# A change to a kernel

A Trainium2 kernel in Tile. Each change is traced through the code before it is run; then its result is given, and at the end why.

## The inputs

From the reference program:

~~~python
D_MODEL = 1024
BATCH = 1
SEQ = 512
DEPTH = 2
N_META = 16
EPS = 1e-6
A_HEADS = 4
A_WIDTH = D_MODEL
A_HEAD_DIM = A_WIDTH // A_HEADS
A_CHUNK = 64
B_WIDTH = D_MODEL
B_BLOCKS = 8
B_BLOCK_DIM = B_WIDTH // B_BLOCKS
B_CONV = 4
LRU_C = 8.0
C_HEADS = D_MODEL // 128
C_QK_DIM = D_MODEL // (2 * C_HEADS)
C_V_DIM = 2 * C_QK_DIM
ROT_DIM = C_QK_DIM // 4
ROPE_THETA = 500000.0
Q_BLOCK = 128
D_FF = 4 * D_MODEL
N_AB = (DEPTH + 1) // 2
N_C = DEPTH // 2
AB_SPLITS = [A_WIDTH, A_WIDTH, A_WIDTH, A_WIDTH, A_HEADS, A_HEADS, B_WIDTH, B_WIDTH]
AB_IN = sum(AB_SPLITS)
C_SPLITS = [C_HEADS * 2 * C_QK_DIM, C_HEADS * 2 * C_QK_DIM, C_HEADS * C_V_DIM]
C_IN = sum(C_SPLITS)
kernel_name = "hybrid_mlstm_rglru_diffattn_trunk"
~~~

The reference program's inputs, by name, type and shape:

~~~text
x: float32 [1, 512, 1024]
meta_tokens: float32 [16, 1024]
norm_mix: float32 [2, 1024]
norm_mlp: float32 [2, 1024]
norm_final: float32 [1024]
ab_w_in: float32 [1, 1024, 6152]
ab_if_bias: float32 [1, 8]
mlstm_norm: float32 [1, 1024]
lru_conv_w: float32 [1, 4, 1024]
lru_conv_b: float32 [1, 1024]
lru_w_r: float32 [1, 8, 128, 128]
lru_b_r: float32 [1, 1024]
lru_w_i: float32 [1, 8, 128, 128]
lru_b_i: float32 [1, 1024]
lru_lambda: float32 [1, 1024]
ab_w_out: float32 [1, 2048, 1024]
c_w_in: float32 [1, 1024, 3072]
c_lambda: float32 [1, 4, 64]
c_subln: float32 [1, 128]
c_w_out: float32 [1, 1024, 1024]
mlp_w1: float32 [2, 1024, 4096]
mlp_w2: float32 [2, 4096, 1024]
~~~

## The kernel

This version passes the check below. Parts that the changes do not touch are left out, as marked.

~~~python
import functools
import math
from contextlib import ExitStack, nullcontext
import numpy as np
import concourse.bass as bass
from concourse import mybir
from concourse.masks import make_identity
F32 = mybir.dt.float32
F32R = mybir.dt.float32r
AF = mybir.ActivationFunctionType
ALU = mybir.AluOpType
AX = mybir.AxisListType
P = 128
T = 528
NM = 16
NR = 512
HV = 264
KB = 8
EPS = 1e-6
LAM_INIT = 0.8 - 0.6 * math.exp(-0.3)
SB = [(0, 128), (128, 128), (256, 96), (352, 96), (448, 80)]
COFF = [0, 528, 928, 1200, 1376]
CTOT = 1456
KBLK = [(0, 72), (72, 72), (144, 128), (272, 128), (400, 128)]
NEG = -(2.0 ** 100)
OUT_K = (range(0, 6), range(6, 8))
SLOTS = ("t2' s0 t1'", '', "s2 t3'", 's1', "o' t0 v", "f' s3")
U_HEAD = 0
U_GATE = 24
U_O = 25
U_LRU = 33
U_OUT0 = 49
U_MLP0 = 65
U_QKV = 129
U_OUT1 = 153
U_MLP1 = 161
N_UNIT = 225
PLAN = """
# ... lines 39 to 41 left out
R3 p1
""".split()
OUT_PUMP = 2
POOL_OPS = "Mm"
POOL_L = {5, 33, 43, 44, 52, 126, 161, 164}
N_S = 31
AHEAD = range(129, 161)
N_KZ = 3
LOAD1 = 9
BOOST = 568
PRI = "EORSdn"
C_NMIX0, C_NMIX1, C_NMLP0, C_NMLP1, C_NFIN, C_MN, C_CW, C_CB, C_BR, C_BI, C_LAM, C_SUB, C_IB, C_FB = (
    0, 8, 16, 24, 32, 40, 48, 80, 88, 96, 104, 112, 113, 114)
N_PK = 116
def unit_of(t):
    a = [int(c) for c in t[1:]]
    if t[0] == "q":
        return U_HEAD + 6 * a[0] + a[1]
    if t[0] == "e":
        return U_GATE
    if t[0] == "o":
        return U_O + a[0]
    return U_LRU + 4 * (a[0] // 2) + a[0] % 2 + (2 if t[0] == "g" else 0)
def trunk(tc, hT, wu, wri, pk, lv, rope, gf, out, probe=None):
    nc = tc.nc
    ctx = ExitStack()
    def dump(name, ap):
        if probe and name in probe:
            nc.sync.dma_start(out=probe[name], in_=ap)
    with ctx:
        cp = ctx.enter_context(tc.tile_pool(name="cp", bufs=1))
        wr = ctx.enter_context(tc.tile_pool(name="wr", bufs=2))
        wp = ctx.enter_context(tc.tile_pool(name="wp", bufs=3))
        big = ctx.enter_context(tc.tile_pool(name="big", bufs=1))
        mmp = ctx.enter_context(tc.tile_pool(name="mmp", bufs=4, space=bass.MemoryType.PSUM))
        axp = ctx.enter_context(tc.tile_pool(name="axp", bufs=4, space=bass.MemoryType.PSUM))
        dr = ctx.enter_context(tc.tile_pool(name="dr", bufs=1, space=bass.MemoryType.DRAM))
        def mmt(name):
            return mmp.tile([P, 512], F32, tag="mm", name=name)
        def axt(name):
            return axp.tile([P, 512], F32, tag="ax", name=name)
        def sc(name, dt=F32, w=T):
            return big.tile([P, T], dt, tag="s", name=name, bufs=N_S)
        def xt(name):
            hi = big.tile([P, T], F32R, tag="x", name=name + "h", bufs=32)
            lo = big.tile([P, T], F32R, tag="x", name=name + "l", bufs=32)
            return hi, lo
        def sub(eng, o, a, b):
            eng.tensor_tensor(out=o, in0=a, in1=b, op=ALU.subtract)
        def split(hl, src, sl=slice(0, T), eng=None):
            nc.scalar.copy(hl[0][:, sl], src)
            sub(eng or nc.vector, hl[1][:, sl], src, hl[0][:, sl].bitcast(F32))
        pkt = cp.tile([P, N_PK], F32, name="pkt")
        nc.sync.dma_start(out=pkt, in_=pk)
        ones = cp.tile([P, P], F32, name="ones")
        nc.vector.memset(ones, 1.0)
        epsc = cp.tile([P, 1], F32, name="epsc")
        nc.vector.memset(epsc, EPS)
        def pc(c, n=1, rows=P):
            return pkt[:rows, c:c + n]
        def pool_or_dve(step):
            return nc.gpsimd if step in POOL_OPS else nc.vector
        def soon():
            return tc.high_priority(offset=BOOST)
        def pri(group):
            return soon() if group in PRI else nullcontext()
        seq = list(range(N_UNIT))
        ready = []
        parts = [[dr.tile([P, 1024], F32, name=f"part{i}{p}") for p in "hl"] for i in AHEAD]
        seq[0:U_OUT0] = [unit_of(t) for t in PLAN if t[0] in "qeocg"]
        seq[U_OUT0:U_OUT0 + 16] = [U_OUT0 + (8 + i) % 16 for i in range(16)]
        state = {"next": 0, "use": 0}
        def emit_load():
            i = state["next"]
            u = seq[i]
            if i in AHEAD:
                wh, wl = (wp.tile([P, 1024], F32R, tag="w" + p, name=f"w{p}{i}") for p in "hl")
                for w, part in zip((wh, wl), parts[i - AHEAD[0]]):
                    nc.sync.dma_start(out=w.bitcast(F32), in_=part)
                ready.append((wh, wl))
                state["next"] += 1
                return
            raw = wr.tile([P, 1024], F32, tag="raw", name=f"raw{i}")
            nc.sync.dma_start(out=raw, in_=wu[u])
            if u >= N_UNIT - 8:
                wh, wl = (wp.tile([P, 1024], F32R, tag="wf" + p, name=f"w{p}{i}", bufs=8) for p in "hl")
            else:
                wh = wp.tile([P, 1024], F32R, tag="wh", name=f"wh{i}")
                wl = None if u == U_GATE else wp.tile([P, 1024], F32R, tag="wl", name=f"wl{i}")
            with soon():
                nc.scalar.copy(wh, raw)
                eng = nc.gpsimd if i in POOL_L else nc.vector
                if u == U_GATE:
                    hi, r = (a.rearrange("p (k c) -> p k c", k=KB) for a in (wh, raw))
                    sub(eng, hi[:, :, 64:100], r[:, :, 0:36], hi[:, :, 0:36].bitcast(F32))
                else:
                    sub(eng, wl, raw, wh.bitcast(F32))
            ready.append((wh, wl))
            state["next"] += 1
        ahead = list(AHEAD)
        made = []
        def make_ahead():
            while made:
                i, hl = made.pop(0)
                for w, part in zip(hl, parts[i - AHEAD[0]]):
                    nc.sync.dma_start(out=part, in_=w.bitcast(F32))
            if ahead:
                i = ahead.pop(0)
                raw = wr.tile([P, 1024], F32, tag="raw", name=f"rawa{i}")
                nc.sync.dma_start(out=raw, in_=wu[seq[i]])
                hl = [wp.tile([P, 1024], F32R, tag="wa" + p, name=f"wa{p}{i}", bufs=1) for p in "hl"]
                nc.scalar.copy(hl[0], raw)
                sub(nc.vector, hl[1], raw, hl[0].bitcast(F32))
                made.append((i, hl))
        def get_w(u):
            while state["next"] <= min(state["use"] + 2, len(seq) - 1):
                emit_load()
            assert seq[state["use"]] == u
            state["use"] += 1
            return ready.pop(0)
        def unit_mm(u, x, lo=0, n=T, mid=None):
            wh, wl = get_w(u)
            mid = mid or state.pop("mid", None)
            cuts = [(lo, n)] if n <= 512 else [(0, HV), (HV, HV)]
            ps = [mmt(f"mm{u}") for _ in cuts]
            for k in range(KB):
                if k == KB // 2 and mid:
                    mid()
                c = slice(k * P, (k + 1) * P)
                terms = [(wh, x[k][0]), (wh, x[k][1])] + ([(wl, x[k][0])] if wl is not None else [])
                for j, (w, xx) in enumerate(terms):
                    for p, (s, m) in zip(ps, cuts):
                        nc.tensor.matmul(p[:, :m], w[:, c], xx[:, s:s + m], start=(k == 0 and j == 0),
                                         stop=(k == KB - 1 and j == len(terms) - 1))
            return [(p[:, :m], slice(s, s + m)) for p, (s, m) in zip(ps, cuts)]
        queue = []
        def pump(n):
            for _ in range(min(n, len(queue))):
                queue.pop(0)()
        def mid_pump(n):
            state["mid"] = functools.partial(pump, n)
        def rsq_of(dst, v, fn, le=False, after=None, src=None):
            y = fn("rqy")
            if le:
                if le == 2:
                    with tc.issue_after(after.ins):
                        pl = nc.scalar.preload_act_table_set("natural_log_exp_and_others")
                    with tc.issue_after(pl.ins):
                        nc.scalar.activation(out=y, in_=v, func=AF.Ln)
                else:
                    nc.scalar.activation(out=y, in_=v, func=AF.Ln)
                nc.scalar.activation(out=y, in_=y, func=AF.Exp, scale=-0.5)
            else:
                p, scale = src or (v, 1.0)
                nc.scalar.activation(out=y, in_=p, func=AF.Abs_reciprocal_sqrt, bias=epsc if src else 0.0, scale=scale)
            a = fn("rqa")
            nc.scalar.activation(out=a, in_=y, func=AF.Square)
            nc.vector.scalar_tensor_tensor(out=a, in0=a, scalar=-0.5, in1=v, op0=ALU.mult, op1=ALU.mult)
            dst = y if dst is None else dst
            nc.vector.scalar_tensor_tensor(out=dst, in0=a, scalar=1.5, in1=y, op0=ALU.add, op1=ALU.mult)
            return dst
        def norm_x(h, gc, lo, tag, late=False):
            x = [xt(f"{tag}x{k}") for k in range(KB)]
            fin = []
            for k in range(KB):
                hk = h[:, k, lo:]
                fin_x = nc.scalar.activation(out=x[k][0][:, lo:], in_=hk, func=AF.Copy, scale=pc(gc + k))
                nc.vector.scalar_tensor_tensor(out=x[k][1][:, lo:], in0=hk, scalar=pc(gc + k),
                                               in1=x[k][0][:, lo:].bitcast(F32), op0=ALU.mult, op1=ALU.subtract)
                if not late:
                    norm_sq(h, lo, k, fin)
            return (x, fin_x) if late else (x, fin)
        def norm_sq(h, lo, k, fin):
            sq = sc("nsq")
            nc.scalar.activation(out=sq[:, lo:], in_=h[:, k, lo:], func=AF.Square)
            if k:
                nc.gpsimd.tensor_tensor(out=fin[0][:, lo:], in0=fin[0][:, lo:], in1=sq[:, lo:], op=ALU.add)
            else:
                fin.append(sq)
        def norm_r(terms, lo, tag, le=False):
            w = (T - lo) // 2
            ps = [axt("nps") for _ in range(2)]
            for b in range(2):
                nc.tensor.matmul(ps[b][:, :w], ones, terms[0][:, lo + b * w:lo + (b + 1) * w], start=True, stop=True)
            v = sc("nv")
            for b in range(2):
                idn = nc.scalar.activation(out=v[:, lo + b * w:lo + (b + 1) * w], in_=ps[b][:, :w], func=AF.Identity,
                                     bias=epsc, scale=1.0 / 1024)
            rstd = big.tile([P, T], F32, tag="rstd", name=tag + "rstd", bufs=2)
            rsq_of(rstd[:, lo:], v[:, lo:], lambda nm: sc(nm)[:, lo:], le=le, after=idn)
            return rstd, v
        def log1p_half(y, fn):
            d = fn("ld")
            nc.vector.tensor_scalar(out=d, in0=y, scalar1=2.0, scalar2=None, op0=ALU.add)
            z = fn("lz")
            nc.vector.reciprocal(out=z, in_=d)
            nc.vector.tensor_tensor(out=z, in0=y, in1=z, op=ALU.mult)
            nc.vector.tensor_tensor(out=d, in0=z, in1=z, op=ALU.mult)
            q = fn("lq")
            nc.vector.tensor_scalar(out=q, in0=d, scalar1=1.0 / 17, scalar2=None, op0=ALU.mult)
            for c in (15, 13, 11, 9, 7, 5, 3):
                nc.vector.scalar_tensor_tensor(out=q, in0=q, scalar=1.0 / c, in1=d, op0=ALU.add, op1=ALU.mult)
            nc.vector.scalar_tensor_tensor(out=q, in0=q, scalar=1.0, in1=z, op0=ALU.add, op1=ALU.mult)
            return q
        h0 = big.tile([P, KB, T], F32, tag="h", name="h0")
        emit_load()
        for k in range(KB):
            nc.sync.dma_start(out=h0[:, k, :], in_=hT[:, k, :])
            if k == LOAD1:
                emit_load()
        ident = cp.tile([P, P], F32, name="ident")
        make_identity(nc, ident)
        onesr = cp.tile([P, P], F32R, name="onesr")
        nc.vector.tensor_copy(out=onesr, in_=ones)
        sq0 = []
        x, last_x = norm_x(h0, C_NMIX0, 0, "a", late=True)
        rsT = cp.tile([P, 5], F32, name="rsT")
        ksc = cp.tile([P, 5], F32, name="ksc")
        aT = cp.tile([P, 5, 4], F32, name="aT")
        crow = dr.tile([4, CTOT + T], F32, name="crow")
        rrow, frow, lrow, arow = (dr.tile([n, T], F32, name=m) for m, n in
                                  (("rrow", 1), ("frow", 4), ("lrow", 4), ("arow", 4)))
        so, ya, yb = [None] * KB, [None] * KB, [None] * KB
        halves = [(0, 256), (256, 272)]
        rstd = v0 = None
        CROW = [(0, 0), (1, 0), (2, 0), (2, 272), (1, 400)]
        heads = {}
        def head(hd, i):
            w = heads.setdefault(hd, {})
            ps = unit_mm(U_HEAD + hd * 6 + i, x)
            if i < 4:
                hl_ = xt(f"qk{i}")
                with soon():
                    for p, t_ in ps:
                        nc.scalar.copy(hl_[0][:, t_], p)
                        sub(nc.vector, hl_[1][:, t_], p, hl_[0][:, t_].bitcast(F32))
                w[i] = hl_
            else:
                t = sc("vr")
                with soon():
                    for p, t_ in ps:
                        nc.scalar.copy(t[:, t_], p)
                w[i] = t
            if len(w) == 6:
# ... lines 286 to 288 left out
            def begin():
                st["cb"] = [sc(f"cb{i}") for i in range(3)]
                st["er"] = sc("erb")
                for J, (s0, sz) in enumerate(SB):
                    n = T - s0
                    nc.sync.dma_start(out=cb(J, P), in_=crow[hd:hd + 1, COFF[J]:COFF[J] + n].partition_broadcast(P))
                    dg = cb(J, sz)[:, :sz]
                    nc.gpsimd.affine_select(out=dg, in_=dg, pattern=[[1, sz]], compare_op=ALU.is_ge, fill=-1.0e30,
                                            base=0, channel_multiplier=-1)
                nc.sync.dma_start(out=st["er"], in_=crow[hd:hd + 1, CTOT:].partition_broadcast(P))
                st["v"] = [[sc(f"v{p}{i}", F32R) for i in range(3)] for p in "hl"]
            def cb(J, sz):
                i, o = CROW[J]
                return st["cb"][i][:sz, o:o + T - SB[J][0]]
            def vv(p, J, sz, b):
                o = (J % 2) * 256 + b * P
                return st["v"][p][J // 2][:sz, o:o + P]
            def vstep(J):
                s0, sz = SB[J]
                pv = axt("pv")
                o = (J % 2) * 256
                for b in range(2):
                    nc.tensor.transpose(pv[:sz, b * P:(b + 1) * P], vr[b][:, s0:s0 + sz], ident)
                th, tl = st["v"][0][J // 2][:sz, o:o + 256], st["v"][1][J // 2][:sz, o:o + 256]
                with pri("v"):
                    nc.scalar.activation(out=th, in_=pv[:sz, :256], func=AF.Copy, scale=rsT[:sz, J:J + 1])
                    nc.vector.scalar_tensor_tensor(out=tl, in0=pv[:sz, :256], scalar=rsT[:sz, J:J + 1],
                                                   in1=th.bitcast(F32), op0=ALU.mult, op1=ALU.subtract)
            def sd(p, J, sz):
                i, o = CROW[J]
                return st["sd"][p][i][:sz, o:o + T - SB[J][0]]
# ... lines 320 to 339 left out
            def acc_mm(ps, t0, tn, terms):
                todo = [(J, s0, sz) for J, (s0, sz) in enumerate(SB) if s0 < t0 + tn]
                cnt = len(todo) * len(terms)
                i = 0
                for (J, s0, sz) in todo:
                    a = max(s0, t0)
                    for (lw, p) in terms:
                        nc.tensor.matmul(ps[:, a - t0:tn], lw(J, sz), sd(p, J, sz)[:, a - s0:t0 + tn - s0],
                                         start=(i == 0), stop=(i == cnt - 1))
                        i += 1
            def nstep(b):
                if b == 0:
                    st["ns"] = [sc(f"ns{i}") for i in range(2)]
                ns = st["ns"][b]
                for (t0, tn) in halves:
                    pnum = axt("pnum")
                    acc_mm(pnum, t0, tn, [(lambda J, sz: vv(0, J, sz, b), 0), (lambda J, sz: vv(0, J, sz, b), 1),
                                          (lambda J, sz: vv(1, J, sz, b), 0)])
                    with pri("n"):
                        nc.vector.tensor_tensor(out=ns[:, t0:t0 + tn], in0=pnum[:, :tn],
                                                in1=so[hd * 2 + b][:, t0:t0 + tn], op=ALU.mult)
            def dstep():
                dn = st["dn"] = sc("dn")
                for (t0, tn) in halves:
                    pden = axt("pden")
                    acc_mm(pden, t0, tn, [(lambda J, sz: onesr[:sz, :], 0), (lambda J, sz: onesr[:sz, :], 1)])
                    nc.scalar.activation(out=dn[:, t0:t0 + tn], in_=pden[:, :tn], func=AF.Square, scale=math.sqrt(EPS))
                nc.vector.tensor_tensor(out=dn, in0=dn, in1=st["er"], op=ALU.max)
                sq = st["sq"] = [sc(f"sq{b}") for b in range(2)]
                for b in range(2):
                    nc.scalar.activation(out=sq[b], in_=st["ns"][b], func=AF.Square)
                pool_or_dve("s").tensor_tensor(out=sq[0], in0=sq[0], in1=sq[1], op=ALU.add)
# ... lines 372 to 409 left out
        def gate_a():
            fT = cp.tile([96, 22], F32, name="fT")
            lT = cp.tile([96, 22], F32, name="lT")
            spread = lambda r: r.rearrange("h t -> (h t)").rearrange("(p c) -> p c", p=96)
            nc.sync.dma_start(out=fT, in_=spread(frow))
            nc.scalar.activation(out=lT, in_=fT, func=AF.Abs)
            gt["exp"] = nc.scalar.activation(out=lT, in_=lT, func=AF.Exp, scale=-1.0)
            hl = log1p_half(lT, lambda nm: cp.tile([96, 22], F32, name=nm + "g"))
            nc.vector.tensor_scalar(out=fT, in0=fT, scalar1=0.0, scalar2=None, op0=ALU.min)
            nc.vector.scalar_tensor_tensor(out=lT, in0=hl, scalar=-2.0, in1=fT, op0=ALU.mult, op1=ALU.add)
            nc.sync.dma_start(out=spread(lrow), in_=lT)
# ... lines 421 to 443 left out
        def gate_c():
            nc.sync.dma_start(out=arow, in_=gt["ar"])
            for J, (s0, sz) in enumerate(SB):
                nc.sync.dma_start(out=aT[:sz, J, :], in_=arow[:, s0:s0 + sz].rearrange("h t -> t h"))
        def out_gate(c):
            ps = unit_mm(U_O + c, x)
            so[c] = sc("so")
            with soon():
                for p, t in ps:
                    nc.vector.tensor_tensor(out=so[c][:, t], in0=p, in1=rstd[:, t], op=ALU.mult)
            nc.scalar.activation(out=so[c], in_=so[c], func=AF.Sigmoid)
        sp = cp.tile([P, 8], F32, name="sp")
        spn = cp.tile([P, 8], F32, name="spn")
        def lru_consts():
            ta = cp.tile([P, 8], F32, name="ta")
            with tc.issue_after(gt["exp"].ins):
                nc.scalar.activation(out=ta, in_=pc(C_LAM, 8), func=AF.Abs)
            nc.scalar.activation(out=ta, in_=ta, func=AF.Exp, scale=-1.0)
            hl2 = log1p_half(ta, lambda nm: cp.tile([P, 8], F32, name=nm))
            nc.vector.tensor_scalar(out=ta, in0=pc(C_LAM, 8), scalar1=-1.0, scalar2=0.0, op0=ALU.mult, op1=ALU.max)
            nc.vector.scalar_tensor_tensor(out=ta, in0=hl2, scalar=2.0, in1=ta, op0=ALU.mult, op1=ALU.add)
            nc.vector.tensor_scalar(out=sp, in0=ta, scalar1=-8.0, scalar2=None, op0=ALU.mult)
            nc.vector.tensor_scalar(out=spn, in0=ta, scalar1=8.0, scalar2=None, op0=ALU.mult)
        GC0 = math.sqrt(2.0 / math.pi)
        lru = {}
        def conv_in(b):
            i, pr = b % 2, b // 2
            if ("gw", pr) not in lru:
                rawg = wr.tile([P, 512], F32, tag="rawg", name="rawg", bufs=1)
                nc.sync.dma_start(out=rawg, in_=wri[pr])
                gw = sc("gh", F32R), sc("gl", F32R)
                split(gw, rawg, slice(0, 512))
                lru["gw", pr] = gw
            xb = sc("xb")
# ... lines 478 to 488 left out
            sp_ = sc("xch", F32R), sc("xcl", F32R)
            split(sp_, xc)
            lru[b] = {"xc": xc, "sp": sp_, "gw": lru["gw", pr]}
        def gate_unit(b):
# ... lines 493 to 498 left out
            nc.scalar.activation(out=t, in_=g, func=AF.Square)
            pool_or_dve("g").tensor_scalar(out=t, in0=t, scalar1=GC0 * 0.044715, scalar2=GC0, op0=ALU.mult, op1=ALU.add)
            pool_or_dve("h").tensor_tensor(out=t, in0=t, in1=g, op=ALU.mult)
            nc.scalar.activation(out=t, in_=t, func=AF.Tanh)
            nc.vector.scalar_tensor_tensor(out=g, in0=t, scalar=1.0, in1=g, op0=ALU.add, op1=ALU.mult)
            lru[b]["g"] = g
        def gates(b):
# ... lines 506 to 510 left out
            for w in range(2):
                c = slice((2 * w + i) * P, (2 * w + i + 1) * P)
                o = sc(f"ri{w}")
                for a in range(2):
                    pg = axt("pg")
                    tk = slice(a * HV, (a + 1) * HV)
                    for t, (ww, xx) in enumerate(((gh, xch), (gh, xcl), (gl, xch))):
                        nc.tensor.matmul(pg[:, :HV], ww[:, c], xx[:, tk], start=(t == 0), stop=(t == 2))
                    lru["sig"] = nc.scalar.activation(out=o[:, tk], in_=pg[:, :HV], func=AF.Sigmoid,
                                                      bias=pc((C_BR, C_BI)[w] + b))
                d["ri"].append(o)
            pool_or_dve("u").tensor_tensor(out=d["ri"][1], in0=d["ri"][1], in1=d["xc"], op=ALU.mult)
        def recur(pr):
            pair = [(2 * pr + i, lru.pop(2 * pr + i)) for i in range(2)]
            with tc.issue_after(lru["sig"].ins):
                for b, d in pair:
                    r = d["ri"][0]
                    d["a"], d["a2"] = sc("a_"), sc("a2")
                    nc.scalar.activation(out=d["a"], in_=r, func=AF.Exp, scale=sp[:, b:b + 1])
                    last = nc.scalar.activation(out=r, in_=r, func=AF.Tanh, scale=spn[:, b:b + 1])
                    nc.scalar.activation(out=d["a2"], in_=d["a"], func=AF.Square)
                    nc.vector.scalar_tensor_tensor(out=d["a2"], in0=d["a2"], scalar=1.0, in1=r, op0=ALU.add, op1=ALU.mult)
# ... lines 533 to 541 left out
        for t in PLAN:
# ... lines 543 to 547 left out
            elif k == "N":
                rstd, v0 = norm_r(sq0, 0, "a")
            else:
                {"q": head, "e": gate_rows, "A": gate_a, "B": gate_b, "C": gate_c, "o": out_gate, "c": conv_in,
                 "g": gate_unit, "G": gates, "R": recur, "p": pump, "m": mid_pump, "K": lru_consts}[k](*a)
        h = big.tile([P, KB, T], F32, tag="h", name="h")
        for k in range(KB):
            nc.sync.dma_start(out=h[:, k, :], in_=hT[:, k, :])
        def add_out(u, c, xx):
            ps = unit_mm(u, xx)
            with soon():
                for p, t in ps:
                    nc.vector.tensor_tensor(out=h[:, c, t], in0=p, in1=h[:, c, t], op=ALU.add)
        def split_all(ys, name):
            r = [xt(f"{name}{k}") for k in range(KB)]
            for k in range(KB):
                split(r[k], ys[k])
            return r
        ybs = split_all(yb, "yb")
# ... lines 567 to 569 left out
        pump(99)
        yas = split_all(ya, "ya")
        for c in range(KB):
            add_out(U_OUT0 + c, c, yas)
        dump("h1", h)
        def mlp(u0, gc, lo, tag, last=None, between=None):
            n = T - lo
            mx, terms = norm_x(h, gc, lo, tag)
            for q in range(4):
                a = []
                for j in range(KB):
                    ps = unit_mm(u0 + q * 16 + j, mx, lo, n)
                    if q == j == 0:
                        rs, _ = norm_r(terms, lo, tag)
                    t = sc("rt")
                    for p, tk in ps:
                        nc.vector.scalar_tensor_tensor(out=t[:, tk], in0=p, scalar=0.0, in1=rs[:, tk],
                                                       op0=ALU.max, op1=ALU.mult)
                    nc.scalar.activation(out=t[:, lo:], in_=t[:, lo:], func=AF.Square)
                    a.append(xt(f"a{j}"))
                    split(a[j], t[:, lo:], slice(lo, T))
                    if between and j % 2:
                        between()
                if q == 3 and last:
                    last(a)
                else:
                    for c in range(KB):
                        ps = unit_mm(u0 + q * 16 + 8 + c, a, lo, n)
                        for p, tk in ps:
                            nc.vector.tensor_tensor(out=h[:, c, tk], in0=p, in1=h[:, c, tk], op=ALU.add)
                        if between and c % 2:
                            between()
        mlp(U_MLP0, C_NMLP0, 0, "m", between=make_ahead)
        make_ahead()
        dump("h2", h)
        x, terms1 = norm_x(h, C_NMIX1, 0, "d")
        tb = [sc(f"tb{i}") for i in range(2)]
        for i in range(2):
            nc.sync.dma_start(out=tb[i], in_=rope[i])
        lvt = cp.tile([1, 4, 64], F32, name="lvt")
        nc.sync.dma_start(out=lvt, in_=lv)
        lp = cp.tile([1, 2, 64], F32, name="lp")
        for i in range(2):
            nc.vector.tensor_tensor(out=lp[:, i, :], in0=lvt[:, 2 * i, :], in1=lvt[:, 2 * i + 1, :], op=ALU.mult)
        ls = cp.tile([1, 2], F32, name="ls")
        nc.vector.tensor_reduce(out=ls, in_=lp, axis=AX.X, op=ALU.add)
        nc.scalar.activation(out=ls, in_=ls, func=AF.Exp)
        lm = cp.tile([1, 1], F32, name="lm")
        sub(nc.vector, lm, ls[:, 0:1], ls[:, 1:2])
        nc.vector.tensor_scalar(out=lm, in0=lm, scalar1=LAM_INIT, scalar2=None, op0=ALU.add)
        psl = axt("psl")
        nc.tensor.matmul(psl[:, 0:1], ones[0:1, :], lm, start=True, stop=True)
        lam = cp.tile([P, 1], F32, name="lam")
        nc.vector.tensor_copy(out=lam, in_=psl[:, 0:1])
        mkf = cp.tile([P, P], F32, name="mkf")
        nc.vector.memset(mkf, 0.0)
        nc.gpsimd.affine_select(out=mkf, in_=mkf, pattern=[[-1, P]], compare_op=ALU.is_ge, fill=NEG, base=0,
                                channel_multiplier=1)
        mkr = cp.tile([P, P], F32R, name="mkr")
        nc.vector.tensor_copy(out=mkr, in_=mkf)
        idr = cp.tile([P, P], F32R, name="idr")
        nc.vector.tensor_copy(out=idr, in_=ident)
        gsub = cp.tile([P, 1], F32, name="gsub")
        nc.vector.tensor_scalar(out=gsub, in0=pc(C_SUB), scalar1=1.0 - LAM_INIT, scalar2=None, op0=ALU.mult)
        shuf = [i for i in range(32)]
        for i in range(8):
            shuf[i], shuf[8 + i] = 8 + i, i
        co = [xt(f"co{hd}") for hd in range(8)]
        kz = [[cp.tile([P, T], F32R, name=f"kz{i}{c}") for c in range(2)] for i in range(N_KZ)]
        for pair in kz:
            for c in range(2):
                nc.gpsimd.memset(pair[c][64 - 64 * c:128 - 64 * c, :].bitcast(F32), 0.0)
        steps = []
        def slot(hd, i):
            for s in SLOTS[i].split():
                g = hd - 1 - s.count("'")
                if 0 <= g < 8:
                    steps[g][s.rstrip("'")]()
        def attend(hd):
            nonlocal rstd
            u = U_QKV + hd * 3
            rot = []
            for w in range(2):
                lo = NM if w == 0 else 0
                n = T - lo
                ps = unit_mm(u + w, x, lo, n, mid=lambda: slot(hd, 1 + 2 * w))
                raw, sh = sc("qr"), sc("qs")
                with soon():
                    for p, tk in ps:
                        nc.scalar.copy(raw[:, tk], p)
                if hd == w == 0:
                    rstd, _ = norm_r(terms1, 0, "d", le=2)
                    for t in tb:
                        nc.vector.tensor_tensor(out=t, in0=t, in1=rstd, op=ALU.mult)
                with pri("R"):
                    nc.vector.stream_shuffle(out=sh[:, lo:], in_=raw[:, lo:], mask=shuf)
                    pool_or_dve("mM"[w]).tensor_tensor(out=raw[:, lo:], in0=raw[:, lo:], in1=tb[0][:, lo:], op=ALU.mult)
                    pool_or_dve("tT"[w]).tensor_tensor(out=sh[:, lo:], in0=sh[:, lo:], in1=tb[1][:, lo:], op=ALU.mult)
                    pool_or_dve("rR"[w]).tensor_tensor(out=raw[:, lo:], in0=raw[:, lo:], in1=sh[:, lo:], op=ALU.add)
                hl_ = (sc("rh", F32R), None if w else sc("rl", F32R))
                with pri("S"):
                    if w:
                        nc.scalar.copy(hl_[0], raw)
                        for c in range(2):
                            own = slice(64 * c, 64 * c + 64)
                            sub(nc.vector, kz[hd % N_KZ][c][own, :], raw[own, :], hl_[0][own, :].bitcast(F32))
                    else:
                        split(hl_, raw[:, lo:], slice(lo, T))
                st2 = [sc(f"st{w}{c}", F32R) for c in range(2)]
                for c in range(2):
                    own, other = slice(64 * c, 64 * c + 64), slice(64 - 64 * c, 128 - 64 * c)
                    nc.sync.dma_start(out=st2[c][own, lo:].bitcast(F32), in_=hl_[0][own, lo:].bitcast(F32))
                    nc.sync.dma_start(out=st2[c][other, lo:].bitcast(F32), in_=hl_[1 - w][own, lo:].bitcast(F32))
                rot.append(st2)
                slot(hd, 2 + 2 * w)
            vr = sc("vr1")
            steps.append(attn_steps(hd, rot, vr))
            ps = unit_mm(u + 2, x, mid=lambda: slot(hd, 5))
            with soon():
                for p, tk in ps:
                    nc.vector.tensor_tensor(out=vr[:, tk], in0=p, in1=rstd[:, tk], op=ALU.mult)
            slot(hd + 1, 0)
        def attn_steps(hd, rot, vr):
            qS, kS = rot
            kL = kz[hd % N_KZ]
            st = {}
            def vstep():
                st["v"] = vt = [[sc(f"v1{p}{i}", F32R) for i in range(2)] for p in "hl"]
                pvs = [axt("pv1"), axt("pv1")]
                for j, (s0, sz) in enumerate(KBLK):
                    c = slice((j % 4) * P, (j % 4 + 1) * P)
                    nc.tensor.transpose(pvs[j // 4][:sz, c], vr[:, s0:s0 + sz], ident)
                with pri("V"):
                    for (i, sz, c) in ((0, 72, slice(0, 256)), (0, P, slice(256, 512)), (1, P, slice(0, P))):
                        nc.scalar.copy(vt[0][i][:sz, c], pvs[i][:sz, c])
                        sub(nc.vector, vt[1][i][:sz, c], pvs[i][:sz, c], vt[0][i][:sz, c].bitcast(F32))
            def sstep(I):
                nk = NM + P * (I + 1)
                es = []
                ss = cp.tile([P, 4], F32, tag="ss", name="ss", bufs=4)
                mx = cp.tile([P, 4], F32, tag="mx", name="mx", bufs=4)
                for c in range(2):
                    qs = slice(NM + I * P, NM + (I + 1) * P)
                    cuts = [(0, HV), (HV, HV)] if nk == T else [(0, nk)]
                    spans = [(axt("psc"), s0, m) for (s0, m) in cuts]
                    nb = cp.tile([P, 1], F32, tag=f"nb{c}", name=f"nb{c}", bufs=4)
                    e = sc(f"e{c}")
                    for r, (d, s0, m) in enumerate(spans):
                        nc.tensor.matmul(d[:, :m], qS[c][:, qs], kS[c][:, s0:s0 + m], start=True, stop=False)
                        nc.tensor.matmul(d[:, :m], qS[c][:, qs], kL[c][:, s0:s0 + m], start=False,
                                         stop=s0 + m != nk)
                        if s0 + m == nk:
                            nc.tensor.matmul(d[:, m - P:m], idr, mkr, start=False, stop=True)
                        with pri("E"):
                            nc.vector.tensor_reduce(out=mx[:, 2 * c + r:2 * c + r + 1], in_=d[:, :m], axis=AX.X, op=ALU.max)
                    with pri("E"):
                        if len(spans) == 2:
                            nc.vector.tensor_tensor(out=mx[:, 2 * c:2 * c + 1], in0=mx[:, 2 * c:2 * c + 1],
                                                    in1=mx[:, 2 * c + 1:2 * c + 2], op=ALU.max)
                        nc.vector.tensor_scalar(out=nb, in0=mx[:, 2 * c:2 * c + 1], scalar1=-0.125, scalar2=None,
                                                op0=ALU.mult)
                        for r, (d, s0, m) in enumerate(spans):
                            nc.scalar.activation(out=e[:, s0:s0 + m], in_=d[:, :m], func=AF.Exp, bias=nb,
                                                 scale=0.125, accum_out=ss[:, c + 2 * r:c + 2 * r + 1])
                    es.append(e)
                with pri("N"):
                    rs2 = cp.tile([P, 2], F32, tag="rs2", name="rs2", bufs=4)
                    if nk == T:
                        nc.vector.tensor_tensor(out=ss[:, 0:2], in0=ss[:, 0:2], in1=ss[:, 2:4], op=ALU.add)
                    nc.vector.reciprocal(out=rs2, in_=ss[:, 0:2])
                    nc.vector.tensor_tensor(out=rs2[:, 1:2], in0=rs2[:, 1:2], in1=lam, op=ALU.mult)
                    pool_or_dve("0123"[I]).tensor_scalar(out=es[1][:, :nk], in0=es[1][:, :nk], scalar1=rs2[:, 1:2], scalar2=None,
                                            op0=ALU.mult)
                    nc.vector.scalar_tensor_tensor(out=es[0][:, :nk], in0=es[0][:, :nk], scalar=rs2[:, 0:1],
                                                   in1=es[1][:, :nk], op0=ALU.mult, op1=ALU.subtract)
                st[I] = es[0]
            def tstep(I):
                if I == 0:
                    st["pp"] = big.tile([P, 2, 1792], F32R, tag="y", name="pp")
                pp = st["pp"]
                pts = [axt("pt")] + ([axt("pt")] if I == 3 else [])
                for j in range(I + 2):
                    s0, sz = KBLK[j]
                    nc.tensor.transpose(pts[j // 4][:sz, (j % 4) * P:(j % 4 + 1) * P], st[I][:, s0:s0 + sz], ident)
                evs = [(pts[0][:72, :256].rearrange("p (a b) -> p a b", a=2),
                        lambda p: pp[:72, p, :1024].rearrange("p (a b) -> p a b", a=2)[:, :, I * P:(I + 1) * P])]
                if I == 1:
                    evs.append((pts[0][:, 256:384], lambda p: pp[:, p, 1024:1152]))
                if I >= 2:
                    evs.append((pts[0][:, 256:512].rearrange("p (a b) -> p a b", a=2),
                                lambda p: pp[:, p, 1024:1792].rearrange("p (a b) -> p a b", a=2)[:, :, (I - 1) * P:I * P]))
                if I == 3:
                    evs.append((pts[1][:, :P], lambda p: pp[:, p, 1408:1536]))
                with pri("T"):
                    for (src, dst) in evs:
                        nc.scalar.copy(dst(0), src)
                        sub(nc.vector, dst(1), src, dst(0).bitcast(F32))
            def ostep():
                pp, vt = st["pp"], st["v"]
                po = st["po"] = axt("po")
                i = 0
                for j, (s0, sz) in enumerate(KBLK):
                    q0 = max(0, j - 1) * P
                    o = (0, 512, 1024, 1536, 1408)[j]
                    c = slice((j % 4) * P, (j % 4 + 1) * P)
                    for (a, b) in ((0, 0), (0, 1), (1, 0)):
                        nc.tensor.matmul(po[:, q0:], vt[a][j // 4][:sz, c], pp[:sz, b, o:o + NR - q0],
# ... lines 777 to 781 left out
            def fstep():
                po, sq = st["po"], st["sq"]
                pq = axt("poq")
                nc.tensor.matmul(pq, ones, sq[:, :NR], start=True, stop=True)
                with pri("F"):
                    v = sq
                    nc.scalar.activation(out=v[:, :NR], in_=pq, func=AF.Identity, bias=epsc, scale=1.0 / P)
                    ors = rsq_of(None, v[:, :NR], lambda nm: sc(nm)[:, :NR], le=True)
                    nc.vector.scalar_tensor_tensor(out=ors, in0=po, scalar=gsub, in1=ors, op0=ALU.mult, op1=ALU.mult)
                    split(co[hd], ors, slice(NM, T))
            f = functools.partial
            return {"s0": f(sstep, 0), "s1": f(sstep, 1), "s2": f(sstep, 2), "s3": f(sstep, 3), "t0": f(tstep, 0),
                    "t1": f(tstep, 1), "t2": f(tstep, 2), "t3": f(tstep, 3), "v": vstep, "o": ostep, "f": fstep}
        for hd in range(8):
            attend(hd)
        for i in range(1, 6):
            slot(8, i)
        for part, ks in enumerate(OUT_K):
            w = None
            for i, (c, k) in enumerate((c, k) for c in range(KB) for k in ks):
                if i % 8 == 0:
                    w = get_w(U_OUT1 + (6 if part else 0) + i // 8)
                    if part == 0 and i // 8 < 3:
                        slot(9, 2 * (i // 8))
                        slot(9, 2 * (i // 8) + 1)
                if k == ks[0]:
                    ps = mmt("mo")
                b = slice((i % 8) * P, (i % 8 + 1) * P)
                for j, (ww, xx) in enumerate(((0, 0), (0, 1), (1, 0))):
                    nc.tensor.matmul(ps, w[ww][:, b], co[k][xx][:, NM:],
                                     start=(k == ks[0] and j == 0), stop=(k == ks[-1] and j == 2))
                if k == ks[-1]:
                    with soon():
                        nc.vector.tensor_tensor(out=h[:, c, NM:], in0=ps, in1=h[:, c, NM:], op=ALU.add)
        dump("h3", h)
        gfr = big.tile([P, 1024], F32, tag="gf", name="gfr")
        nc.sync.dma_start(out=gfr, in_=gf.partition_broadcast(P))
        h_t = []
        def turn_h(t):
            r = big.tile([P, 1024], F32, tag="ht", name="ht", bufs=4)
            for half in range(2):
                pt = axt("pht")
                for c in range(4):
                    nc.tensor.transpose(pt[:, c * P:(c + 1) * P], h[:, 4 * half + c, NM + t * P:NM + (t + 1) * P], ident)
                nc.scalar.copy(r[:, half * 512:(half + 1) * 512], pt)
            h_t.append(r)
        def final_quarter(a):
            w = [get_w(N_UNIT - 8 + k) for k in range(KB)]
            for t in range(4):
                tk = slice(NM + t * P, NM + (t + 1) * P)
                turn_h(t)
                spans = [(0, 512), (512, 512)] if t < 3 else [(0, 512), (512, 256), (768, 256)]
                ss = cp.tile([P, 3], F32, tag="fss", name="fss", bufs=2)
                pss = [mmt("mf") for _ in spans]
# ... lines 836 to 838 left out
                for n, k in order:
                    f0, m = spans[n]
                    for i, (aa, ww) in enumerate(((0, 0), (1, 0), (0, 1))):
                        nc.tensor.matmul(pss[n][:, :m], a[k][aa][:, tk], w[k][ww][:, f0:f0 + m],
                                         start=(k == 0 and i == 0), stop=(k == KB - 1 and i == 2))
                z, g = sc("z")[:, :512], sc("zg")[:, :512]
                z2 = sc("z2")[:, :512]
                for n, (f0, m) in enumerate(spans):
                    o = (z if f0 < 512 else z2)[:, f0 % 512:f0 % 512 + m]
                    with soon():
                        nc.vector.tensor_tensor(out=o, in0=pss[n][:, :m], in1=h_t[t][:, f0:f0 + m], op=ALU.add)
                        nc.scalar.activation(out=sc("zq")[:, :m], in_=o, func=AF.Square, accum_out=ss[:, n:n + 1])
                nc.gpsimd.tensor_tensor(out=g, in0=z, in1=gfr[:, :512], op=ALU.mult)
                y, v, b, c = (cp.tile([P, 1], F32, tag=f"f{i}", name=f"f{i}", bufs=2) for i in "yvbc")
                with soon():
                    if len(spans) == 3:
                        nc.vector.tensor_tensor(out=ss[:, 0:1], in0=ss[:, 0:1], in1=ss[:, 1:2], op=ALU.add)
                    nc.vector.tensor_tensor(out=c, in0=ss[:, 0:1], in1=ss[:, len(spans) - 1:len(spans)], op=ALU.add)
                    nc.scalar.activation(out=y, in_=c, func=AF.Abs_reciprocal_sqrt, bias=epsc, scale=1.0 / 1024)
                    nc.vector.tensor_scalar(out=v, in0=c, scalar1=1.0 / 1024, scalar2=EPS, op0=ALU.mult, op1=ALU.add)
                    nc.vector.tensor_tensor(out=b, in0=y, in1=y, op=ALU.mult)
                    nc.vector.scalar_tensor_tensor(out=b, in0=b, scalar=-0.5, in1=v, op0=ALU.mult, op1=ALU.mult)
                    nc.vector.scalar_tensor_tensor(out=y, in0=b, scalar=1.5, in1=y, op0=ALU.add, op1=ALU.mult)
                    nc.scalar.activation(out=g, in_=g, func=AF.Copy, scale=y)
                    nc.scalar.dma_start(out=out[t * P:(t + 1) * P, 0:512], in_=g)
                    nc.vector.scalar_tensor_tensor(out=z2, in0=z2, scalar=y, in1=gfr[:, 512:], op0=ALU.mult,
                                                   op1=ALU.mult)
                    nc.sync.dma_start(out=out[t * P:(t + 1) * P, 512:1024], in_=z2)
        mlp(U_MLP1, C_NMLP1, NM, "n", last=final_quarter)
def lay_out(x, meta_tokens, norm_mix, norm_mlp, norm_final, ab_w_in, ab_if_bias, mlstm_norm, lru_conv_w, lru_conv_b,
# ... lines 869 to 874 left out
    wu = np.zeros((N_UNIT, P, KB, P), f)
    def put(u, m):
        wu[u, :, :, :m.shape[1]] = m.reshape(KB, P, m.shape[1]).transpose(1, 0, 2)
# ... lines 878 to 881 left out
    for hd in range(4):
# ... lines 883 to 902 left out
    for hd in range(8):
# ... lines 904 to 912 left out
    def cols(c, v):
        pk[:, c:c + v.size // P] = v.reshape(-1, P).T
# ... lines 915 to 940 left out
def kernel(**inputs):
# ... lines 942 to 947 left out
    args = [nc.dram_tensor(k, v.shape, mybir.dt.from_np(v.dtype), kind="ExternalInput").ap()
            for k, v in arrays.items()]
    args.append(nc.dram_tensor("out", (NR, 1024), F32, kind="ExternalOutput").ap())
# ... lines 951 to 955 left out
~~~

## The check

Each version is built for the chip and then run in the instruction-level simulator with its race detector on. The run must end, and the outputs must be finite and agree with the reference within bounds. A version can fail by a data race, a semaphore race, a deadlock, NaN or inf, wrong values, a read of memory that it has not written, or a refusal by the build. The simulator fills memory that was never written with NaN and refuses most reads of bytes that still belong to an earlier tile. Tile gives a tile its slot at its first write; tiles of one tag take their slots in the order in which the code first writes them, while other ready work may be reordered; a deadlock over slots is found when the kernel is built.

## Change 1, to the kernel above

~~~diff
--- before.py
+++ after.py
@@ -588,7 +588,7 @@
                     nc.scalar.activation(out=t[:, lo:], in_=t[:, lo:], func=AF.Square)
                     a.append(xt(f"a{j}"))
                     split(a[j], t[:, lo:], slice(lo, T))
-                    if between and j % 2:
+                    if between and (q or j > 3) and j % 2:
                         between()
                 if q == 3 and last:
                     last(a)
~~~

### Trace

1. The diff has one hunk, inside `mlp`, in the `j` loop. The condition `if between and j % 2:` becomes `if between and (q or j > 3) and j % 2:`. It alters how often `make_ahead` runs during `mlp(U_MLP0, ...)`. That function touches the tags `raw`, `wah`, `wal`, the lists `ahead` and `made`, and the DRAM tiles `parts`. No shape, PSUM bank or hand-written semaphore is altered. `mlp(U_MLP1, ...)` passes no `between`, so it is unaffected.

2. Calls before the change. For each `q` in 0..3, the `j` loop calls at j = 1, 3, 5, 7, and the `c` loop calls at c = 1, 3, 5, 7, since `last` is None here and the else branch runs at q = 3 too. That is 8 per quarter and 32 in all. After it comes the lone `make_ahead()`, call 33. `AHEAD = range(129, 161)` holds 32 entries, so 32 makes plus one flush matches exactly.

3. Calls after the change. At q = 0, j = 1 has `j > 3` false, and j = 3 also false, so both are skipped. j = 5 and 7 still call. q = 0 gives 2 + 4 = 6. For q = 1, 2, 3 `q` is true, so each gives 8. The sum is 30, and the trailing call makes 31.

4. `make_ahead` by hand. Call 1: `made` is empty, so nothing is stored; `ahead.pop(0)` gives 129, its split is written to `wah`/`wal`, and `(129, hl)` goes to `made`. Call 2: stores 129 into `parts[0]`, then makes 130. Call n stores entry 128 + n - 1 and makes entry 128 + n. Middle trip, call 16: stores 143, makes 144. Call 30 (q = 3, c = 7): stores 157, makes 158. Call 31 (trailing): stores 158, makes 159.

5. Step 4 leaves entry 159 in `made`, split in SBUF but not stored, and entry 160 still in `ahead`. Does any other line flush them? The printed uses of `made` and `ahead` are only in `make_ahead`, and its printed callers are `between=make_ahead` and the single `make_ahead()` after the MLP. So the only writer, `nc.sync.dma_start(out=part, in_=w.bitcast(F32))`, never runs for `parts[30]` or `parts[31]`.

6. Are those parts read? `emit_load` with `i in AHEAD` runs `nc.sync.dma_start(out=w.bitcast(F32), in_=part)` from `parts[i - AHEAD[0]]`, so i = 159 reads `parts[30]` and i = 160 reads `parts[31]`. There is no fallback to `wu`. Indices 129..152 are the 24 QKV units and 153..160 the 8 `U_OUT1` units. `get_w` loads up to `state["use"] + 2`, so `get_w(157)` loads 159 and `get_w(158)` loads 160. The `OUT_K` loop asks for 6 units in part 0 (48 pairs) and 2 in part 1 (16 pairs), the latter being `U_OUT1 + 6` and `+ 7`, that is 159 and 160. Both loads are emitted and their tiles feed matmuls into `h`.

7. Could the earlier part loads suffer by running ahead of the stores? At the end of the MLP, `get_w(127)` loads 129 and `get_w(128)` loads 130. Both were stored by calls 2 and 3, in quarter 0, earlier in code order. Tile orders the read behind the write, so this closes.

8. Could a part tile hold other bytes instead? `parts` are separate DRAM tiles, `name=f"part{i}{p}"`, in the `bufs=1` pool, and none is an input. Nothing else names `parts[30]`, so its first access is a read. These four tiles (h and l of 159 and 160) have no write at all.

9. The leftover `wa` tiles of 159 are written and then never stored. That costs no slot conflict, since no later `wa` tile is made. Fewer uses of `raw` add no wait. No deadlock follows here.

10. Weighing: the skipped calls break the exact count of 33, so two weight units are read from DRAM that no instruction writes. This is certain on every schedule. The unwritten read comes before any NaN it would spread through `h` to `out`, so the forecast is a read of never-written memory, with NaN as the second naming of the same fault.

Verdict before the run: it reads memory that it has not written, or goes out of bounds (chance of passing: 2 in 100).

### Result

The version produced NaN or inf.

~~~text
NonfiniteError: part159h_141 has 131072 nan elements, 100%
~~~

## Trying a fix

Step 5 found this fault: `part159h` is the high half in `parts[30]`, which no DMA fills. Its 128 x 1024 elements are the 131072 reported as NaN. A repair must finish units 159 and 160 without restoring the two skipped calls, so the trailing call must drain both lists.

~~~diff
--- before.py
+++ after.py
@@ -601,5 +601,6 @@
                             between()
         mlp(U_MLP0, C_NMLP0, 0, "m", between=make_ahead)
-        make_ahead()
+        while ahead or made:
+            make_ahead()
         dump("h2", h)
         x, terms1 = norm_x(h, C_NMIX1, 0, "d")
~~~

After 30 calls inside the MLP, the loop runs three times: it stores 158, 159 and 160, makes 159 and 160, then ends with both lists empty. All 64 part tiles are written before the loads that read them are emitted. The risk is slot waiting, since each `wa` tag has one buffer, but each store precedes the next make in code order. No new tile size or tag is added, so a second fault is unlikely. Chance of passing: 96 in 100.

The patched version passed the check.

The run confirms that draining both lists gives passing outputs; the patched version was not run on a chip. It cures the fault and leaves both calls at q = 0 skipped, as the change has them. "the trailing call must drain both lists" is too strong: two extra plain `make_ahead()` calls after the MLP, or two more calls in its later quarters, would also serve. What it gives up is the interleaving of the calls that make 159 and 160 with the MLP's units in code order.

## Why change 1 failed

The rule comes from the code: `make_ahead` stores what the previous call made, so 32 entries through a two-step pipeline need 32 calls plus one. In the kernel before the change, 32 + 1 calls protected these reads.

A chip would be harmed too (not run): the code would feed whatever DRAM held as weights of the last two `U_OUT1` units into `h`.

The trace in hindsight. The forecast of a failure and its cause were right; the verdict named a read of unwritten memory, and the run recorded the same fault as NaN, which step 10 gave as its second naming. Steps 3 and 4 decided it, and both hold on a recount, as do the loads by `get_w(157)` and `get_w(158)` in step 6. The result bears out step 8: the part tile gave NaN, not bytes of another tile, and the one named is the h half of 159, in line with the load order in step 6. The patched version brings the count back to 33 calls, 30 in the MLP and three after it, and its pass shows no second fault behind the first. Steps 5 and 8 looked at printed callers and uses, so they took it that no left-out line stores these parts; the NaN bears that out for the h half of 159.

To carry over. When a change thins the calls that advance a software pipeline, count the remaining calls against the entries plus the flush calls, and check that every buffer read later gets its store.
